# A change to a kernel

A Trainium2 kernel in Tile. Each change is traced through the code before it is run; then its result is given, and at the end why.

## The inputs

From the reference program:

~~~python
D_MODEL = 1024
BATCH = 1
SEQ = 256
DEPTH = 2
MEM_LEN = 256
LRU_WIDTH = D_MODEL // 2
LRU_BLOCKS = 8
LRU_BLOCK_DIM = LRU_WIDTH // LRU_BLOCKS
LRU_CONV = 4
LRU_C = 8.0
NSA_HEADS = 8
NSA_KV_HEADS = 2
HEAD_DIM = 64
CMP_LEN = 32
CMP_STRIDE = 16
CMP_HIDDEN = 128
SEL_BLOCK = 64
SEL_TOP = 16
WINDOW = 512
NSA_QBLOCK = 64
ROPE_THETA = 500000.0
ROT_DIM = HEAD_DIM // 4
SC_WIDTH = D_MODEL
SC_CONV = 3
XA_HEADS = 4
XA_HEAD_DIM = D_MODEL // XA_HEADS
N_GROUPS = 4
EXPERTS_PER_GROUP = 4
N_EXPERTS = N_GROUPS * EXPERTS_PER_GROUP
TOP_K = 2
D_EXPERT = D_MODEL // 2
EPS = 1e-6
NEG = -1e30
FORCE = 1e9
N_EVEN = (DEPTH + 1) // 2
N_ODD = DEPTH // 2
MIX_WIDTH = LRU_WIDTH + NSA_HEADS * HEAD_DIM
EVEN_SPLITS = (LRU_WIDTH, LRU_WIDTH, NSA_HEADS * HEAD_DIM) + (NSA_KV_HEADS * HEAD_DIM,) * 6 + (NSA_HEADS * 3,)
EVEN_PROJ = int(sum(EVEN_SPLITS))
EVEN_OFFSETS = tuple(int(o) for o in np.cumsum(EVEN_SPLITS)[:-1])
kernel_name = 'hybrid_rglru_nsa_shortconv_hmoe'
~~~

The reference program's inputs, by name, type and shape:

~~~text
x: float32 [1, 256, 1024]
mem: float32 [1, 256, 1024]
positions: int32 [1, 256]
norm_mix: float32 [2, 1024]
norm_xattn: float32 [2, 1024]
norm_mem: float32 [2, 1024]
norm_ffn: float32 [2, 1024]
norm_final: float32 [1024]
even_w_in: float32 [1, 1024, 2328]
even_w_out: float32 [1, 1024, 1024]
lru_conv_w: float32 [1, 4, 512]
lru_conv_b: float32 [1, 512]
lru_w_r: float32 [1, 8, 64, 64]
lru_b_r: float32 [1, 512]
lru_w_i: float32 [1, 8, 64, 64]
lru_b_i: float32 [1, 512]
lru_lambda: float32 [1, 512]
nsa_cmp_pos_k: float32 [1, 32, 64]
nsa_cmp_w1_k: float32 [1, 2048, 128]
nsa_cmp_w2_k: float32 [1, 128, 64]
nsa_cmp_pos_v: float32 [1, 32, 64]
nsa_cmp_w1_v: float32 [1, 2048, 128]
nsa_cmp_w2_v: float32 [1, 128, 64]
odd_w_in: float32 [1, 1024, 3072]
odd_conv_w: float32 [1, 3, 1024]
odd_w_out: float32 [1, 1024, 1024]
xa_wq: float32 [2, 1024, 1024]
xa_wk: float32 [2, 1024, 1024]
xa_wv: float32 [2, 1024, 1024]
xa_wo: float32 [2, 1024, 1024]
moe_w_group: float32 [2, 1024, 4]
moe_b_group: float32 [2, 4]
moe_w_expert: float32 [2, 1024, 16]
moe_b_expert: float32 [2, 16]
moe_w_gate: float32 [2, 16, 1024, 512]
moe_w_up: float32 [2, 16, 1024, 512]
moe_w_down: float32 [2, 16, 512, 1024]
~~~

## The kernel

This version passes the check below. Parts that the changes do not touch are left out, as marked.

~~~python
from contextlib import ExitStack, nullcontext
import numpy as np
import concourse.bass as bass
import concourse.tile as tile
from concourse import mybir
from concourse._compat import with_exitstack
F32 = mybir.dt.float32
F32R = mybir.dt.float32r
BF16 = mybir.dt.bfloat16
I32 = mybir.dt.int32
AF = mybir.ActivationFunctionType
ALU = mybir.AluOpType
AX = mybir.AxisListType
PSUM = bass.MemoryType.PSUM
D = 1024
T = 256
TT = 2
J = 8
NEG = -1e30
EPS = 1e-6
NE = 16
DE = 512
CAP = 64
NX = 7
C_GELU = 0.7978845608028654
A_GELU = 0.044715
def bits(v, n):
    m, e = np.frexp(v)
    return float(np.ldexp(np.floor(np.ldexp(m, n)), int(e) - n))
def pieces(v, n, count):
    out = []
    for _ in range(count - 1):
        p = bits(v, n)
        out.append(p)
        v -= p
    out.append(float(np.float32(v)))
    return out
TWO_PI = pieces(6.283185307179586476925286766559, 10, 5)
INV_FREQ = [float(v) for v in (500000.0 ** (-np.arange(8) / 8.0)).astype(np.float32)]
@with_exitstack
def hybrid_trunk_kernel(ctx: ExitStack, tc: tile.TileContext, x, mem, positions, norm_mix, norm_xattn,
# ... lines 42 to 47 left out
    V, S, P, G = nc.vector, nc.scalar, nc.tensor, nc.gpsimd
    const = ctx.enter_context(tc.tile_pool(name="const", bufs=1))
    act8 = ctx.enter_context(tc.tile_pool(name="act8", bufs=4))
    kvp = ctx.enter_context(tc.tile_pool(name="kvp", bufs=1))
    spl = ctx.enter_context(tc.tile_pool(name="spl", bufs=3))
    sm = ctx.enter_context(tc.tile_pool(name="sm", bufs=2))
    wpool = ctx.enter_context(tc.tile_pool(name="wpool", bufs=6))
    psum = {t: ctx.enter_context(tc.tile_pool(name="ps" + t, bufs=n, space=PSUM))
            for t, n in (("A", 3), ("B", 2), ("C", 2), ("O", 1))}
    mctx = ExitStack()
    mix = mctx.enter_context(tc.tile_pool(name="mix", bufs=1))
    def bank(tag, name="ps"):
        return psum[tag].tile([128, 512], F32, tag=tag, name=name + tag)
    def busy(w, src, n):
        ps = bank("O", "busy")
        for _ in range(n):
            P.matmul(ps[:, 0:src.free_size()], w, src, start=True, stop=True)
    def b8(name, dt=F32):
        return act8.tile([128, 2048], dt, tag="b8", name=name)
    def x8(shape, name, dt=F32):
        return extra.tile(shape, dt, tag="x", name=name)
    def first(n=4000):
        return tc.high_priority(offset=n)
    ones_b = const.tile([128, 128], BF16, name="ones_b")
    V.memset(ones_b, 1.0)
    busy(ones_b, ones_b[:, None, :].to_broadcast([128, 4, 128]), 16)
    h = const.tile([128, TT, D], F32, name="h")
    for tt in range(TT):
        nc.sync.dma_start(h[:, tt, :], x[0, tt * 128:(tt + 1) * 128, :])
    jp = mix.tile([128, 128], I32, name="jp")
    G.iota(jp, pattern=[[1, 128]], base=0, channel_multiplier=-1)
    ident = const.tile([128, 128], F32, name="ident")
    V.tensor_scalar(ident, jp, 0.0, None, op0=ALU.is_equal)
    ident_b = mix.tile([128, 128], BF16, name="ident_b")
    V.tensor_copy(ident_b, ident)
    caus_b = mix.tile([128, 128], BF16, name="caus_b")
    V.tensor_scalar(caus_b, jp, 0.0, NEG, op0=ALU.is_gt, op1=ALU.mult)
    upper_b = const.tile([128, 128], BF16, name="upper_b")
    V.tensor_scalar(upper_b, jp, 0.0, None, op0=ALU.is_gt)
    iota64 = const.tile([128, CAP], F32, name="iota64")
    G.iota(iota64, pattern=[[1, CAP]], base=1, channel_multiplier=0, allow_small_or_imprecise_dtypes=True)
    earlier = const.tile([128, 4, 4], F32, name="earlier")
    G.iota(earlier, pattern=[[1, 4], [-1, 4]], base=0, channel_multiplier=0, allow_small_or_imprecise_dtypes=True)
    V.tensor_scalar(earlier, earlier, 0.0, None, op0=ALU.is_gt)
    cm_i = mix.tile([128, TT, 15], F32, name="cm_i")
    G.iota(cm_i, pattern=[[128, TT], [-16, 15]], base=-31, channel_multiplier=1,
           allow_small_or_imprecise_dtypes=True)
    cm01 = mix.tile([128, TT, 15], F32, name="cm01")
    V.tensor_scalar(cm01, cm_i, 0.0, None, op0=ALU.is_ge)
    cmneg = mix.tile([128, TT, 15], F32, name="cmneg")
    V.tensor_scalar(cmneg, cm_i, 0.0, NEG, op0=ALU.is_lt, op1=ALU.mult)
    two_id = const.tile([128, 20], F32, name="two_id")
    V.tensor_add(two_id, ident[:, 0:20], ident[:, 64:84])
    mhalf = const.tile([128, 2], F32, name="mhalf")
    V.memset(mhalf, -0.5)
    gains = {}
    def load_gain(nm, src, l):
        t = const.tile([128, J], F32, name=f"{nm}{l}")
        nc.sync.dma_start(t, src[l].rearrange("(p j) -> p j", j=J))
        gains[nm, l] = t
    rows = mix.tile([88, 128], F32, name="rows")
# ... lines 109 to 122 left out
    def load_router(l):
        t = const.tile([128, J, 20], F32, name=f"wr{l}")
        nc.sync.dma_start(t[:, :, 0:4], moe_w_group[l].rearrange("(p j) e -> p j e", j=J))
        nc.sync.dma_start(t[:, :, 4:20], moe_w_expert[l].rearrange("(p j) e -> p j e", j=J))
        wr.append(t)
        b = const.tile([128, 20], F32, name=f"rb{l}")
        nc.sync.dma_start(b[:, 0:4], moe_b_group[l:l + 1, :].broadcast_to([128, 4]))
        nc.sync.dma_start(b[:, 4:20], moe_b_expert[l:l + 1, :].broadcast_to([128, 16]))
        rb.append(b)
        G.tensor_mul(t, t, gains["ffn", l][:, :, None].to_broadcast([128, J, 20]))
    def square_sum(src, acc, eng):
        junk = (sm if eng == "S" else mix).tile([128, 512], BF16, name="junk" + eng, tag="junk" + eng, bufs=1)
        if eng == "S":
            S.activation(junk, src, AF.Square, accum_out=acc)
        else:
            V.scalar_tensor_tensor(junk, src, 1.0, src, op0=ALU.mult, op1=ALU.mult, accum_out=acc)
    def sumsq(src, engs="SV"):
        ss = sm.tile([128, 2, TT], F32, name="ss")
        for tt in range(TT):
            for half in range(2):
                square_sum(src[:, tt, half * 512:(half + 1) * 512], ss[:, half, tt:tt + 1], engs[half])
        return ss
    ss_of_h = []
    def h_add(tt, half, ps, ss=None):
        hs = h[:, tt, half * 512:(half + 1) * 512]
        V.tensor_add(hs, hs, ps)
        if ss is not None:
            square_sum(hs, ss[:, half, tt:tt + 1], "S")
    def new_ss():
        ss = sm.tile([128, 2, TT], F32, name="ss2")
        ss_of_h.append(ss)
        return ss
    def rstd_of(ss):
        ms = sm.tile([128, TT], F32, name="ms")
        V.tensor_add(ms, ss[:, 0, :], ss[:, 1, :])
        V.tensor_scalar(ms, ms, 1.0 / D, EPS, op0=ALU.mult, op1=ALU.add)
        rs = sm.tile([128, TT], F32, name="rs")
        G.tensor_tensor(rs, ms, mhalf, op=ALU.pow)
        return rs
    def norm_T(src, ss, g, name, xs, tags="BC"):
        rs = rstd_of(ss)
        V.tensor_scalar(xs[:, 0, :], src[:, 0, :], rs[:, 0:1], None, op0=ALU.mult)
# ... lines 165 to 179 left out
    def wtile(shape, name="w"):
        return wpool.tile(shape, F32, tag="w", name=name)
    def load_cols(w2d, c0, n, jlo, jn):
        t = wtile([128, jn, n])
        nc.sync.dma_start(t, w2d.rearrange("(p j) n -> p j n", j=J)[:, jlo:jlo + jn, c0:c0 + n])
        return t
    def load_blk(w2d, c0, n, klo, kn):
        t = wtile([128, kn, n])
        nc.sync.dma_start(t, w2d.rearrange("(k p) n -> p k n", p=128)[:, klo:klo + kn, c0:c0 + n])
        return t
    def split(t):
        a, n = t.shape[1], t.shape[2]
        hi = spl.tile([128, a, n], F32R, tag="hi", name="hi")
        lo = spl.tile([128, a, n], F32R, tag="lo", name="lo")
        S.copy(hi, t)
        V.tensor_sub(lo, t, hi.bitcast(F32))
        return hi, lo
    def unit_splits(t):
        n = t.shape[2]
        per = 1024 // n
        out = []
        for s0 in range(0, t.shape[1], per):
            hi, lo = split(t[:, s0:s0 + per, :])
            out += [(hi[:, jj], lo[:, jj]) for jj in range(per)]
        return out
    def proj_T(loads, xh, xl, ps):
        for load, k0 in loads:
            parts = unit_splits(load())
            for tt in range(TT):
                sl = slice(tt * 128, (tt + 1) * 128)
                for jj, (hi, lo) in enumerate(parts):
                    k = k0 + jj
                    P.matmul(ps[tt], xh[:, k, sl], hi, start=(k == 0), stop=False)
                    P.matmul(ps[tt], xh[:, k, sl], lo, start=False, stop=False)
                    P.matmul(ps[tt], xl[:, k, sl], hi, start=False, stop=(k == J - 1))
            yield
    def proj_F(loads, xh, xl, ps):
        for load, k0 in loads:
# ... lines 218 to 237 left out
            yield
    def col_loads(w2d, c0, n=512):
        if n == 256:
            return [(lambda: load_cols(w2d, c0, n, 0, 8), 0)]
        return [(lambda j0=j0: load_cols(w2d, c0, n, j0, 4), j0) for j0 in (0, 4)]
    def blk_loads(w2d, c0):
        return [(lambda k0=k0: load_blk(w2d, c0, 512, k0, 4), k0) for k0 in (0, 4)]
    def gen_F(w2d, c0, n, xh, xl, use):
        ps = [bank("A", "F").rearrange("p (f t) -> p f t", f=2) for _ in range(n // 256)]
        for last, _ in enumerate(proj_F(col_loads(w2d, c0, n), xh, xl, ps)):
            if last == (0 if n == 256 else 1):
                for i, b in enumerate(ps):
                    use(i, b)
            yield
    def gen_T(loads, xh, xl, use):
        ps = [bank("A", "T") for _ in range(TT)]
        for last, _ in enumerate(proj_T(loads, xh, xl, ps)):
            if last == 1:
                for tt in range(TT):
                    use(tt, ps[tt])
            yield
    def run(gen, n=10 ** 6):
        for _ in range(n):
            if next(gen, 0) == 0:
                return
    kv_tiles = {}
    def gen_kv(l):
        m = kvp.tile([128, 2048], F32, tag="VM", name=f"mem{l}").rearrange("p (t d) -> p t d", t=TT)
        for tt in range(TT):
# ... lines 267 to 269 left out
        KT = kvp.tile([128, J, T], F32, tag="KT", name="KT")
        for half in range(2):
            def use(i, b):
                S.copy(KT[:, half * 4 + 2 * i:half * 4 + 2 * i + 2, :], b)
            yield from gen_F(xa_wk[l], half * 512, 512, mh, ml, use)
        VM = kvp.tile([128, TT, D], F32, tag="VM", name="VM")
        kv_tiles[l] = KT, VM
        for half in range(2):
            def use(tt, b):
                S.copy(VM[:, tt, half * 512:(half + 1) * 512], b)
            yield from gen_T(col_loads(xa_wv[l], half * 512), mh, ml, use)
    def out_proj(loads_of, xh, xl):
        ss = new_ss()
        for half in range(2):
            def use(tt, b):
                h_add(tt, half, b, ss)
            run(gen_T(loads_of(half), xh, xl, use))
    def cross_attn(l, kv, n_before, n_mid):
# ... lines 288 to 292 left out
            def use(i, b):
                S.copy(qT[:, half * 4 + 2 * i:half * 4 + 2 * i + 2, :], b)
            run(gen_F(xa_wq[l], half * 512, 512, xh, xl, use))
        run(kv, n_mid)
        KT, VM = kv_tiles[l]
        Pt = x8([128, TT, 4, T], "Pt")
        PT = x8([128, 2, 4, T], "PT")
        scale = 1.0 / 16.0
        units = [(tt, hp) for tt in range(TT) for hp in range(2)]
        sco = {}
        def score(u):
            tt, hp = units[u]
            s = sco[u] = bank("B", "s").rearrange("p (h m) -> p h m", h=2)
            for hh in range(2):
                hd = 2 * hp + hh
                for k in range(2):
                    P.matmul(s[:, hh, :], qT[:, 2 * hd + k, tt * 128:(tt + 1) * 128], KT[:, 2 * hd + k, :],
                             start=(k == 0), stop=(k == 1))
        with first():
            score(0)
            score(1)
            for u, (tt, hp) in enumerate(units):
                s = sco.pop(u)
                mx = sm.tile([128, 2], F32, name="xmx")
                V.tensor_reduce(mx, s, axis=AX.X, op=ALU.max)
                nm = sm.tile([128, 2], F32, name="xnm")
                V.tensor_scalar(nm, mx, -scale, None, op0=ALU.mult)
                su = sm.tile([128, 2], F32, name="xsu")
# ... lines 321 to 323 left out
                rc = sm.tile([128, 2], F32, name="xrc")
# ... lines 325 to 347 left out
    def route(mp, l, hT, rs, between):
        lg_ps = bank("C", "lg")[:, 0:T]
        lgT = mp.tile([128, T], F32, name="lgT", tag="s2", bufs=3)
# ... lines 351 to 360 left out
        for tt in range(TT):
            P.matmul(lp[:, tt, :], lgT[:, tt * 128:(tt + 1) * 128], two_id, start=True, stop=True)
        busy(ident, lgT, 8)
        def small(name, *shape):
            return sm.tile([128] + list(shape), F32, name=name, bufs=1)
        NG = 5 * TT
        lo = small("lo", NG, 4)
        for tt in range(TT):
# ... lines 369 to 371 left out
        scratch = mp.tile([128, 512], F32, name="scratch", tag="s2", bufs=3)
        above, ties = (scratch[:, i * 160:(i + 1) * 160].rearrange("p (g e f) -> p g e f", e=4, f=4) for i in (0, 1))
        V.tensor_tensor(ties, a, b, op=ALU.is_equal)
        V.tensor_mul(ties, ties, earlier[:, None, :, :].to_broadcast([128, NG, 4, 4]))
        V.tensor_tensor(above, a, b, op=ALU.is_gt)
        V.tensor_add(above, above, ties)
        rank = small("rank", NG, 4)
        V.tensor_reduce(rank, above, axis=AX.X, op=ALU.add)
        one, s12 = small("one", NG, 4), small("s12", NG, 4)
        V.tensor_scalar(one, rank, 0.0, None, op0=ALU.is_equal)
        V.tensor_scalar(s12, rank, 1.0, None, op0=ALU.is_le)
        def experts(x):
            return x.rearrange("p (t g) e -> p t g e", t=TT)[:, :, 1:5, :]
        def group_of(x):
            return x.rearrange("p (t g) e -> p t g e", t=TT)[:, :, 0, :]
        shape = [128, TT, 4, 4]
        gsel = group_of(one)[:, :, :, None].to_broadcast(shape)
        selb = sm.tile([128, TT, NE], BF16, name="selb", bufs=1)
# ... lines 390 to 396 left out
        posm = small("posm", TT, NE)
        V.scalar_tensor_tensor(posm, cps[:, 0:2, :], 1.0, selb, op0=ALU.add, op1=ALU.mult)
        m1, m2 = small("m1", NG), small("m2", NG)
        V.tensor_reduce(m1, lo, axis=AX.X, op=ALU.max)
# ... lines 401 to 407 left out
        V.tensor_reduce(m2, second, axis=AX.X, op=ALU.add)
        gs = small("gs", TT)
        V.tensor_reduce(gs, gx, axis=AX.X, op=ALU.add)
# ... lines 411 to 414 left out
        V.tensor_scalar(wa, m2, 1.0, None, op0=ALU.add)
# ... lines 416 to 422 left out
        G.tensor_add(two, two, first_w)
        gate = small("gate", TT, NE)
        G.tensor_tensor(gate.rearrange("p t (g e) -> p t g e", g=4), experts(two), gsel, op=ALU.mult)
        cmax = small("cmax", 1)
        V.tensor_reduce(cmax, cps[:, 2, :], axis=AX.X, op=ALU.max)
        over = sm.tile([128, 1], I32, name="over", bufs=1)
        V.tensor_scalar(over, cmax, float(-CAP), None, op0=ALU.add)
        return gate, posm, over
    def dispatch(mp, l, xs, gate, posm, e0, n):
        Pm = mp.tile([128, TT, n, CAP], F32R, name="Pm", tag="s2", bufs=3)
        PG = mp.tile([128, TT, n, CAP], F32, name="PG", tag="s2", bufs=3)
        for tt in range(TT):
            V.tensor_tensor(Pm[:, tt], iota64[:, None, :].to_broadcast([128, n, CAP]),
                            posm[:, tt, e0:e0 + n, None].to_broadcast([128, n, CAP]), op=ALU.is_equal)
            G.tensor_tensor(PG[:, tt], Pm[:, tt].bitcast(F32),
                            gate[:, tt, e0:e0 + n, None].to_broadcast([128, n, CAP]), op=ALU.mult)
        N = n * CAP
        Xg = [mp.tile([128, J, 128], F32, name="XgT", tag="XgT", bufs=2) for _ in range(n // 2)]
        per = 512 // N
        def gather(lo, hi):
            for j0 in range(lo, hi, per):
                ps = bank("B", "g").rearrange("p (j s) -> p j s", j=per)
                for jj in range(per):
                    i = 0
                    for tt in range(TT):
                        for part in xs:
                            P.matmul(ps[:, jj, :], part[:, tt, :, j0 + jj],
                                     Pm[:, tt].rearrange("p e s -> p (e s)"), start=(i == 0), stop=(i == 3))
                            i += 1
                for jj in range(per):
                    j = j0 + jj
                    for pi in range(n // 2):
                        src, g = ps[:, jj, pi * 128:(pi + 1) * 128], gains["ffn", l][:, j:j + 1]
                        if j % 2:
                            S.activation(Xg[pi][:, j, :], src, AF.Copy, scale=g)
                        else:
                            V.tensor_scalar(Xg[pi][:, j, :], src, g, None, op0=ALU.mult)
        pairs = [[X] for X in Xg]
        def rest():
            gather(J // 2, J)
            for pi in range(n // 2):
                PT = mp.tile([128, T], F32R, name="PT", bufs=2)
                gsl = mp.tile([128, 1], F32, name="gsl", bufs=3)
                pj = sm.tile([128, T], BF16, name="pj", tag="junkS", bufs=1)
                ptp = bank("C", "pt")[:, 0:T]
                for tt in range(TT):
                    P.transpose(ptp[:, tt * 128:(tt + 1) * 128],
                                PG[:, tt, 2 * pi:2 * pi + 2, :].rearrange("p e s -> p (e s)"), ident)
                V.tensor_scalar(PT, ptp, 0.0, None, op0=ALU.is_gt)
                S.activation(pj, ptp, AF.Copy, accum_out=gsl)
                pairs[pi] += [PT, gsl]
        gather(0, J // 2)
        return pairs, rest
    DOWN = [(0, D, 0, 2), (0, D, 2, 2)]
    DOWN_LAST = [(0, 512, 0, 4), (512, 512, 0, 2), (512, 512, 2, 2)]
    DOWN_ROWS = [(c0, 512, j, 1) for c0 in (0, 512) for j in range(4)]
    def pair_chunks(l, e0, step, down):
        for w3 in (moe_w_gate[l], moe_w_up[l]):
            for j0 in range(0, J, step):
                for i in range(2):
                    yield [step, DE], w3[e0 + i].rearrange("(p j) f -> p j f", j=J)[:, j0:j0 + step, :]
        w3 = [moe_w_down[l][e0 + i].rearrange("(p j) n -> p j n", j=4) for i in range(2)]
        for c0, cn, j0, jn in down:
            for i in range(2):
                yield [jn, cn], w3[i][:, j0:j0 + jn, c0:c0 + cn]
    class Stream:
        def __init__(self, chunks, ring):
            self.chunks, self.ring, self.n, self.ready = chunks, ring, 0, []
            for _ in ring:
                self.load()
        def load(self):
            c = next(self.chunks, None)
            if c is None:
                return
# ... lines 497 to 501 left out
            for i, (pool, tag) in enumerate(slot):
                t = pool.tile([128, n, cols], F32, tag=tag, name="we")
# ... lines 504 to 506 left out
        def take(self, n):
            out, self.ready = self.ready[:n], self.ready[n:]
            return out
        def used(self, n):
            for _ in range(n):
                self.load()
    class Direct:
        def __init__(self, chunks, pool):
            self.chunks, self.pool = chunks, pool
        def take(self, n):
            t = self.pool.tile([128, n, 1, 512], F32, tag="XgT", name="wov", bufs=2)
            for i in range(n):
                nc.sync.dma_start(t[:, i], next(self.chunks)[1])
            return [[t[:, i, 0, :]] for i in range(n)]
        def used(self, n):
            pass
    def expert_pair(mp, stream, pair, step, cuts, ss=None, rest=None):
        XgT = pair[0]
        acc = {}
        for nm in "gu":
            acc[nm] = bank("A", "e" + nm)
            for j0 in range(0, J, step):
                with first() if rest else nullcontext():
                    ws = stream.take(2)
                    for jj in range(step):
                        j = j0 + jj
                        for i in range(2):
                            P.matmul(acc[nm][i * 64:(i + 1) * 64, :], XgT[:, j, i * 64:(i + 1) * 64], ws[i][jj],
                                     start=(j == 0), stop=(j == J - 1))
                    stream.used(2)
                    if rest:
                        rest()
                        rest = None
        PT, gsl = pair[1:]
        hs = mp.tile([128, DE], F32, name="hs", tag="s2", bufs=3)
        S.activation(hs, acc["g"], AF.Tanh, scale=0.5)
        V.scalar_tensor_tensor(hs, hs, 1.0, acc["g"], op0=ALU.add, op1=ALU.mult)
        V.scalar_tensor_tensor(hs, hs, 0.5, acc["u"], op0=ALU.mult, op1=ALU.mult)
        hp = bank("C", "h").rearrange("p (j s) -> p j s", j=4)
        h4 = hs.rearrange("p (f j) -> p f j", j=4)
        for j in range(4):
            P.transpose(hp[:, j, :], h4[:, :, j], ident)
        hT = mp.tile([128, 4, 128], F32, name="hT", tag="s2", bufs=3)
        S.copy(hT, hp)
        py = [bank("A", "ey"), bank("O", "ey")]
        def down(nh, j, i, w):
            P.matmul(py[nh][i * 64:(i + 1) * 64, :], hT[:, j, i * 64:(i + 1) * 64], w,
                     start=(j == 0), stop=(j == 3))
        def back(nh):
            yh = mp.tile([128, 512], F32R, name="yh", tag="s2", bufs=3)
            yl = mp.tile([128, 512], F32R, name="yl", tag="s2", bufs=3)
            S.activation(yh, py[nh], AF.Copy, scale=gsl)
            V.scalar_tensor_tensor(yl, py[nh], gsl, yh.bitcast(F32), op0=ALU.mult, op1=ALU.subtract)
            for tt in range(TT):
                po = bank("B", "po")
                ts_ = slice(tt * 128, (tt + 1) * 128)
                P.matmul(po, PT[:, ts_], yh, start=True, stop=False)
                P.matmul(po, PT[:, ts_], yl, start=False, stop=True)
                h_add(tt, nh, po, ss)
        for c0, cn, j0, jn in cuts:
            ws = stream.take(2)
            halves = range(c0 // 512, (c0 + cn) // 512)
            for jj in range(jn):
                for nh in halves:
                    for i in range(2):
                        down(nh, j0 + jj, i, ws[i][jj][:, nh * 512 - c0:nh * 512 - c0 + 512])
            stream.used(2)
            if j0 + jn == 4:
                for nh in halves:
                    back(nh)
    def moe(l, ring, fill=None, n_fill=0):
        with ExitStack() as mctx:
            mp = mctx.enter_context(tc.tile_pool(name=f"moe{l}", bufs=1, reuse_waits="tile"))
            if fill is not None:
                run(fill, n_fill)
            stream = Stream((c for e in range(0, NE, 2) for c in pair_chunks(l, e, 4, DOWN_LAST if e == NE - 2 else DOWN)), ring)
            with first():
                rs = rstd_of(ss_of_h[-1])
                hT = [mp.tile([128, J // 2, T], F32, name="hTr", tag="XgT", bufs=2) for _ in range(2)]
                s4 = h.rearrange("p t (a j) -> p t a j", j=J)
                for jp2 in range(J // 2):
                    ps = bank("BC"[jp2 % 2], "n").rearrange("p (j t) -> p j t", j=2)
                    for jj in range(2):
                        for tt in range(TT):
                            P.transpose(ps[:, jj, tt * 128:(tt + 1) * 128], s4[:, tt, :, 2 * jp2 + jj], ident)
                    (S.copy if jp2 % 2 else V.tensor_copy)(hT[jp2 // 2][:, jp2 % 2 * 2:jp2 % 2 * 2 + 2, :], ps)
                xsh = b8("xsh", F32R).rearrange("p (t d) -> p t d", t=TT)
                xsl = b8("xsl", F32R).rearrange("p (t d) -> p t d", t=TT)
                V.tensor_scalar(xsh[:, 0, :], h[:, 0, :], rs[:, 0:1], None, op0=ALU.mult)
                S.activation(xsh[:, 1, :], h[:, 1, :], AF.Copy, scale=rs[:, 1:2])
                def low_part():
                    V.scalar_tensor_tensor(xsl[:, 0, :], h[:, 0, :], rs[:, 0:1], xsh[:, 0, :].bitcast(F32),
                                           op0=ALU.mult, op1=ALU.subtract)
                    for c in (slice(0, 512), slice(512, D)):
                        t = mp.tile([128, 512], F32, name="xt", tag="s2", bufs=3)
                        S.activation(t, h[:, 1, c], AF.Copy, scale=rs[:, 1:2])
                        G.tensor_sub(xsl[:, 1, c], t, xsh[:, 1, c].bitcast(F32))
                xs = [t.rearrange("p t (a j) -> p t a j", j=J) for t in (xsh, xsl)]
                gate, posm, over = route(mp, l, hT, rs, low_part)
                posm2 = sm.tile([128, TT, NE], F32, name="posm2", bufs=1)
                G.tensor_copy(posm2, posm)
            for q in range(4):
                if q == 3:
                    n_over = nc.values_load(over[0:1, 0:1])
                    with tc.If(n_over > 0):
                        with tc.For_i(0, 3, 1):
                            V.tensor_scalar(posm2, posm2, float(-CAP), None, op0=ALU.add)
                            rest = Direct((c for e in range(0, NE, 2) for c in pair_chunks(l, e, 1, DOWN_ROWS)), mp)
                            for e in range(0, NE, 2):
                                pairs, last_part = dispatch(mp, l, xs, gate, posm2, e, 2)
                                last_part()
                                expert_pair(mp, rest, pairs[0], 1, DOWN_ROWS)
                with first(4000 if q == 0 else 1000):
                    pairs, last_part = dispatch(mp, l, xs, gate, posm, 4 * q, 4)
                    if q:
                        last_part()
                for pi, pair in enumerate(pairs):
                    last = q == 3 and pi == 1
                    expert_pair(mp, stream, pair, 4, DOWN_LAST if last else DOWN, new_ss() if last else None,
                                last_part if q == pi == 0 else None)
    def even_mixer(kv_fill):
        w = even_w_in[0]
        load_gain("mix", norm_mix, 0)
        xh, xl = norm_T(h, sumsq(h), gains["mix", 0], "x", kvp.tile([128, TT, D], F32, tag="KT", name="xs"))
        Xp = mix.tile([128, 2, 2, 128], F32, name="Xp")
        def use_kc(i, ps):
            for kv in range(2):
                for g in range(2):
                    for par in range(2):
                        (V.tensor_copy if par else S.copy)(Xp[par * 64:(par + 1) * 64, kv, g, :],
                                                           ps[g * 64:(g + 1) * 64, kv, par::2])
        run(gen_F(w, 1536, 256, xh, xl, use_kc))
        wgl = mix.tile([128, J, 24], F32, name="wgl")
        nc.sync.dma_start(wgl, w.rearrange("(p j) n -> p j n", j=J)[:, :, 2304:2328])
        load_rows()
        pos_i = mix.tile([128, TT], I32, name="pos_i")
        nc.sync.dma_start(pos_i, positions[0].rearrange("(t p) -> p t", p=128))
        w2 = {}
        for nm, src in (("k", nsa_cmp_w2_k), ("v", nsa_cmp_w2_v)):
            t = mix.tile([128, 64], F32, name=f"w2{nm}")
            nc.sync.dma_start(t, src[0])
            w2[nm] = t
        kv_tm = mix.tile([128, TT, 512], F32, name="kv_tm")
        run(gen_T(col_loads(w, 1792), xh, xl, lambda tt, b: S.copy(kv_tm[:, tt, :], b)))
        glh = mix.tile([128, J, 24], F32R, name="glh")
        gll = mix.tile([128, J, 24], F32R, name="gll")
# ... lines 653 to 659 left out
        glT = mix.tile([24, T], F32, name="glT")
# ... lines 661 to 671 left out
        pf = mix.tile([128, TT], F32, name="pf", bufs=1)
        V.tensor_copy(pf, pos_i)
        def t16(name):
            return mix.tile([128, TT, 8], F32, name=name, bufs=1)
# ... lines 676 to 680 left out
        def rint(o, i, sc):
            V.tensor_scalar(o, i, sc, magic, op0=ALU.mult, op1=ALU.add)
            V.tensor_scalar(o, o, -magic, None, op0=ALU.add)
# ... lines 684 to 686 left out
        def red(kk, f):
            V.scalar_tensor_tensor(r, kk, -f, r, op0=ALU.mult, op1=ALU.add)
# ... lines 689 to 703 left out
        V.tensor_tensor(kt, kt, r, op=ALU.max)
        V.tensor_scalar(kt, kt, -1.0, 1.5707963267948966, op0=ALU.mult, op1=ALU.add)
        S.activation(cs, kt, AF.Sin)
        q_tm = mix.tile([128, TT, 512], F32, name="q_tm", tag="qtm")
        def use_q(tt, b):
            S.copy(q_tm[:, tt, :].rearrange("p (hh g d) -> p g hh d", g=2, hh=4),
                   b.rearrange("p (g hh d) -> p g hh d", g=2, hh=4))
        run(gen_T(col_loads(w, 1024), xh, xl, use_q))
        kcT = mix.tile([128, 15], F32, name="kcT")
        vc = mix.tile([15, 2, 64], F32, name="vc")
        for kv in range(2):
            Xq = mix.tile([128, 16, 2, 15], F32, name="Xq", tag="Pu", bufs=2)
# ... lines 716 to 725 left out
            hcT = mix.tile([128, 30], F32, name="hcT")
            t1 = mix.tile([128, 30], F32, name="ht1")
# ... lines 728 to 745 left out
        qr = mix.tile([128, TT, 512], F32, name="qr", tag="qr")
        G.tensor_copy(qr.rearrange("p t (h d) -> p (t h) d", d=64)[:, :, 16:],
                      q_tm.rearrange("p t (h d) -> p (t h) d", d=64)[:, :, 16:])
        rt = [mix.tile([128, 8, 8], F32, name=f"rt{i}", bufs=1) for i in range(4)]
        def rope(srcs, dsts, tt, n):
            a, b = srcs
            shp = [128, n, 8]
            c_b = cs[:, tt, None, :].to_broadcast(shp)
            s_b = sn[:, tt, None, :].to_broadcast(shp)
            tl = [t[:, 0:n, :] for t in rt]
            V.tensor_mul(tl[0], a, c_b)
            V.tensor_mul(tl[1], b, s_b)
            V.tensor_mul(tl[2], b, c_b)
            V.tensor_mul(tl[3], a, s_b)
            V.tensor_sub(dsts[0], tl[0], tl[1])
            V.tensor_add(dsts[1], tl[2], tl[3])
        qnT = mix.tile([128, 4, T], F32, name="qnT")
        qrT = mix.tile([128, 4, T], F32, name="qrT")
        kT = mix.tile([128, 2, T], F32, name="kT")
        for tt in range(TT):
# ... lines 766 to 781 left out
        gates = mix.tile([128, TT, 8, 3], F32, name="gates")
        gp = bank("C", "tp")[:, 0:48]
        for tt in range(TT):
            P.transpose(gp[:, tt * 24:(tt + 1) * 24], glT[:, tt * 128:(tt + 1) * 128], ident[0:24, 0:24])
        gates2 = gates.rearrange("p t h b -> p (t h b)")
        S.activation(gates2, gp, AF.Tanh, scale=0.5)
        V.tensor_scalar(gates2, gates2, 0.5, 0.5, op0=ALU.mult, op1=ALU.add)
        xlr = mix.tile([128, 4, T + 3], F32, name="xlr", tag="xlr")
# ... lines 790 to 792 left out
        on = mix.tile([128, 4, T], F32, name="on")
        for tt in range(TT):
            ts_ = slice(tt * 128, (tt + 1) * 128)
            O4 = bank("O", "O").rearrange("p (h t) -> p h t", h=4)
            Pc = mix.tile([128, 2, 4, 15], F32, name="Pc")
# ... lines 798 to 804 left out
            mx = mix.tile([128, 8], F32, name="cmx", bufs=2)
# ... lines 806 to 808 left out
            su = mix.tile([128, 8], F32, name="csu", bufs=2)
# ... lines 810 to 814 left out
            for g in range(2):
# ... lines 816 to 818 left out
                PcT = mix.tile([15, 4, 128], F32, name="PcT", tag="PTu", bufs=2)
# ... lines 820 to 822 left out
            N = 128 * (tt + 1)
            units = [(br, h0) for br in range(2) for h0 in range(0, 4, nh)]
            for ui, (br, h0) in enumerate(units):
                Pu = mix.tile([128, 2, nh, N], F32, name="Pu", tag="Pu", bufs=2)
# ... lines 827 to 835 left out
                mx = mix.tile([128, 2, nh], F32, name="smx", tag="smx", bufs=2)
                for g in range(2):
                    V.tensor_reduce(mx[:, g, :], ss[g], axis=AX.X, op=ALU.max)
                nm = mix.tile([128, 2, nh], F32, name="snm", tag="snm", bufs=2)
                V.tensor_scalar(nm, mx, -sc, None, op0=ALU.mult)
                su = mix.tile([128, 2, nh], F32, name="ssu", tag="ssu", bufs=2)
# ... lines 842 to 848 left out
                for g in range(2):
# ... lines 850 to 854 left out
                    PT = mix.tile([128, tt + 1, nh, 128], F32, name="PTu", tag="PTu", bufs=2)
# ... lines 856 to 862 left out
        def t4(name):
            return mix.tile([128, 4], F32, name=name, bufs=1)
        ax, y, z, z2, pl, sp2 = (t4(n) for n in ("spa", "spy", "spz", "spz2", "spp", "sp2"))
        V.tensor_scalar(ax, lam, -1.0, None, op0=ALU.mult)
        V.tensor_tensor(y, ax, lam, op=ALU.min)
        ee = t4("spe")
        V.memset(ee, 2.718281828459045)
        G.tensor_tensor(y, ee, y, op=ALU.pow)
        V.tensor_scalar(z, y, 2.0, None, op0=ALU.add)
# ... lines 872 to 879 left out
        V.tensor_scalar(ax, ax, 0.0, None, op0=ALU.max)
        V.scalar_tensor_tensor(sp2, z, 2.0, ax, op0=ALU.mult, op1=ALU.add)
        V.tensor_scalar(sp2, sp2, 2.0, None, op0=ALU.mult)
        hb = mix.tile([128, 8], F32, name="hb", bufs=1)
        V.tensor_scalar(hb, RT[:, 20:28], 0.5, None, op0=ALU.mult)
        bd = {}
        for nm, src in (("r", lru_w_r), ("i", lru_w_i)):
            t = mix.tile([128, 4, 128], F32, name=f"bd{nm}")
# ... lines 888 to 892 left out
        gel = mix.tile([128, 4, T], F32, name="gel")
        run(gen_F(w, 512, 512, xh, xl, lambda i, b: S.copy(gel[:, 2 * i:2 * i + 2, :], b)))
        xc = mix.tile([128, 4, T], F32, name="xc", tag="qr")
        tr = mix.tile([128, 4, T], F32, name="tr")
        ti = mix.tile([128, 4, T], F32, name="ti")
        rc = mix.tile([128, 4, T], F32, name="rc", tag="qtm")
        tg = mix.tile([128, 4, T], F32, name="tg", tag="xlr")
# ... lines 900 to 904 left out
        for b in range(4):
            ps = bank("A", "lg").rearrange("p (f t) -> p f t", f=2)
            for i, nm in enumerate("ri"):
                P.matmul(ps[:, i, :], bd[nm][:, b, :], xc[:, b, :], start=True, stop=True)
            for i, dst in enumerate((tr, ti)):
                S.activation(dst[:, b, :], ps[:, i, :], AF.Tanh, bias=hb[:, 4 * i + b:4 * i + b + 1], scale=0.5)
            S.activation(tr[:, b, :], tr[:, b, :], AF.Tanh, bias=sp2[:, b:b + 1], scale=sp2[:, b:b + 1])
            G.tensor_scalar(rc[:, b, :], tr[:, b, :], 1.0, None, op0=ALU.add)
            V.reciprocal(rc[:, b, :], rc[:, b, :])
            G.tensor_mul(tr[:, b, :], tr[:, b, :], rc[:, b, :])
            G.tensor_mul(rc[:, b, :], rc[:, b, :], tr[:, b, :])
            V.scalar_tensor_tensor(ti[:, b, :], ti[:, b, :], 1.0, xc[:, b, :], op0=ALU.add, op1=ALU.mult)
            G.tensor_scalar(tr[:, b, :], tr[:, b, :], -2.0, 1.0, op0=ALU.mult, op1=ALU.add)
        S.activation(tg, gel, AF.Square)
        G.tensor_scalar(tg, tg, A_GELU, 1.0, op0=ALU.mult, op1=ALU.add)
        G.tensor_mul(tg, tg, gel)
        S.activation(tg, tg, AF.Tanh, scale=C_GELU)
        G.tensor_scalar(tg, tg, 1.0, None, op0=ALU.add)
        G.tensor_mul(tg, tg, gel)
        run(kv_fill, 2)
        S.activation(rc, rc, AF.Sqrt)
        yh = b8("yh", F32R).rearrange("p (f t) -> p f t", f=J)
        yl = b8("yl", F32R).rearrange("p (f t) -> p f t", f=J)
        for b in range(4):
            V.tensor_mul(ti[:, b, :], ti[:, b, :], rc[:, b, :])
            V.tensor_tensor_scan(xc[:, b, :], tr[:, b, :], ti[:, b, :], 0.0, op0=ALU.mult, op1=ALU.add)
            V.scalar_tensor_tensor(xc[:, b, :], xc[:, b, :], 0.5, tg[:, b, :], op0=ALU.mult, op1=ALU.mult)
            S.copy(yh[:, b, :], xc[:, b, :])
# ... lines 933 to 936 left out
        def loads(half):
            c0 = half * 512
            def attn_rows():
                b = wtile([128, 4, 512])
                for g in range(2):
                    nc.sync.dma_start(b[g * 64:(g + 1) * 64], even_w_out[0, 512 + g * 256:768 + g * 256, c0:c0 + 512]
                                      .rearrange("(k d) n -> d k n", d=64))
                return b
            return [(lambda: load_blk(even_w_out[0], c0, 512, 0, 4), 0), (attn_rows, 4)]
# ... lines 946 to 969 left out
            def use_b(i, ps):
                y2 = yc[:, 2 * i:2 * i + 2, :]
                fs = slice(4 * half + 2 * i, 4 * half + 2 * i + 2)
                V.tensor_mul(y2, y2, ps)
                S.copy(yh[:, fs, :], y2)
                V.tensor_sub(yl[:, fs, :], y2, yh[:, fs, :].bitcast(F32))
            run(gen_F(w, c0, 512, xh, xl, use_b))
        out_proj(lambda half: blk_loads(odd_w_out[0], half * 512), yh, yl)
    RT = const.tile([128, 88], F32, name="RT")
# ... lines 979 to 981 left out
    extra = ctx.enter_context(tc.tile_pool(name="extra", bufs=NX, reuse_waits="tile"))
    load_gain("xat", norm_xattn, 0)
    load_gain("ffn", norm_ffn, 0)
    load_router(0)
    cross_attn(0, kv0, 2, 2)
    x, b = [[(extra, "x")]], [[(act8, "b8")]]
    ring = (x * (NX - 3) + b + [[(kvp, "KT")]] + x * 2 + [[(kvp, "VM")]] + x + b + [[(wpool, "w")]] * 6
            + [[(spl, "hi"), (spl, "lo")]] * 3)
    moe(0, ring)
    load_gain("mem", norm_mem, 1)
    kv1 = gen_kv(1)
    load_gain("mix", norm_mix, 1)
    load_gain("xat", norm_xattn, 1)
    load_gain("ffn", norm_ffn, 1)
    load_router(1)
    odd_mixer(kv1, 1)
    cross_attn(1, kv1, 4, 4)
    moe(1, ring)
    with first():
        gf = extra.tile([128, D], F32, name="gf", tag="x")
        nc.sync.dma_start(gf, norm_final.rearrange("(a d) -> a d", a=1).broadcast_to([128, D]))
    hg = [spl.tile([128, D], F32, name="hg", tag=t) for t in ("hi", "lo")]
    quarters = [(half, tt, slice(half * 512, (half + 1) * 512)) for half in range(2) for tt in range(TT)]
    for n, (half, tt, sl) in enumerate(quarters):
        (V if n == 3 else G).tensor_mul(hg[tt][:, sl], h[:, tt, sl], gf[:, sl])
    rs = rstd_of(ss_of_h[-1])
    for half, tt, sl in quarters:
# ... lines 1009 to 1013 left out
_INS = ['x', 'mem', 'positions', 'norm_mix', 'norm_xattn', 'norm_mem', 'norm_ffn', 'norm_final', 'even_w_in',
# ... lines 1015 to 1018 left out
_OUTS = [((1, 256, 1024), 'float32')]
def kernel(**inputs):
# ... lines 1021 to 1024 left out
    for name in _INS:
        a = np.ascontiguousarray(inputs[name])
        arrays[f"in_{name}_dram"] = a
        args.append(nc.dram_tensor(f"in_{name}_dram", a.shape, mybir.dt.from_np(a.dtype), kind="ExternalInput").ap())
    for i, (shape, dtype) in enumerate(_OUTS):
        dt = mybir.dt.from_np(np.dtype(dtype))
        args.append(nc.dram_tensor(f"out_{i}_dram", shape, dt, kind="ExternalOutput").ap())
# ... lines 1032 to 1036 left out
~~~

## The check

Each version is built for the chip and then run in the instruction-level simulator with its race detector on. The run must end, and the outputs must be finite and agree with the reference within bounds. A version can fail by a data race, a semaphore race, a deadlock, NaN or inf, wrong values, a read of memory that it has not written, or a refusal by the build. The simulator fills memory that was never written with NaN and refuses most reads of bytes that still belong to an earlier tile. Tile gives a tile its slot at its first write; tiles of one tag take their slots in the order in which the code first writes them, while other ready work may be reordered; a deadlock over slots is found when the kernel is built. The race detector takes semaphore waits and drains, with what follows from them, as order. Queue order serves between TensorE's matmuls and transposes, except in the row-tile case below; on another engine it does not order a compute instruction's write after an earlier compute instruction's read, whatever the distance. It also counts as data races, when nothing orders them, two engines on one PSUM bank and 32-partition quadrant, reads included; two matmuls from different row tiles of one tiling mode into one bank and quadrant; and two Pool instructions in which different Q7 cores both read or both write the same 16 partitions, the cores being counted from each operand's start partition. A wait on an engine's compute instruction covers its earlier compute instructions. Most reads of SBUF or PSUM bytes last written under another tensor's name are refused, padding included.

## Change 1, to the kernel above

~~~diff
--- before.py
+++ after.py
@@ -7,6 +7,7 @@
 F32 = mybir.dt.float32
 F32R = mybir.dt.float32r
 BF16 = mybir.dt.bfloat16
+F16 = mybir.dt.float16
 I32 = mybir.dt.int32
 AF = mybir.ActivationFunctionType
 ALU = mybir.AluOpType
@@ -22,6 +23,8 @@
 DE = 512
 CAP = 64
 NX = 7
+SCALE = 1024.0
+BREAK = 4
 C_GELU = 0.7978845608028654
 A_GELU = 0.044715
 def bits(v, n):
@@ -129,7 +132,9 @@
         nc.sync.dma_start(b[:, 0:4], moe_b_group[l:l + 1, :].broadcast_to([128, 4]))
         nc.sync.dma_start(b[:, 4:20], moe_b_expert[l:l + 1, :].broadcast_to([128, 16]))
         rb.append(b)
-        G.tensor_mul(t, t, gains["ffn", l][:, :, None].to_broadcast([128, J, 20]))
+        g = gains["ffn", l]
+        G.tensor_mul(t, t, g[:, :, None].to_broadcast([128, J, 20]))
+        G.tensor_scalar(g, g, 1.0 / SCALE, None, op0=ALU.mult)
     def square_sum(src, acc, eng):
         junk = (sm if eng == "S" else mix).tile([128, 512], BF16, name="junk" + eng, tag="junk" + eng, bufs=1)
         if eng == "S":
@@ -429,12 +434,12 @@
         V.tensor_scalar(over, cmax, float(-CAP), None, op0=ALU.add)
         return gate, posm, over
     def dispatch(mp, l, xs, gate, posm, e0, n):
-        Pm = mp.tile([128, TT, n, CAP], F32R, name="Pm", tag="s2", bufs=3)
+        Pm = mp.tile([128, TT, n, CAP], F16, name="Pm", tag="s2", bufs=3)
         PG = mp.tile([128, TT, n, CAP], F32, name="PG", tag="s2", bufs=3)
         for tt in range(TT):
             V.tensor_tensor(Pm[:, tt], iota64[:, None, :].to_broadcast([128, n, CAP]),
                             posm[:, tt, e0:e0 + n, None].to_broadcast([128, n, CAP]), op=ALU.is_equal)
-            G.tensor_tensor(PG[:, tt], Pm[:, tt].bitcast(F32),
+            G.tensor_tensor(PG[:, tt], Pm[:, tt],
                             gate[:, tt, e0:e0 + n, None].to_broadcast([128, n, CAP]), op=ALU.mult)
         N = n * CAP
         Xg = [mp.tile([128, J, 128], F32, name="XgT", tag="XgT", bufs=2) for _ in range(n // 2)]
@@ -477,14 +482,23 @@
     DOWN_LAST = [(0, 512, 0, 4), (512, 512, 0, 2), (512, 512, 2, 2)]
     DOWN_ROWS = [(c0, 512, j, 1) for c0 in (0, 512) for j in range(4)]
     def pair_chunks(l, e0, step, down):
+        parts = []
         for w3 in (moe_w_gate[l], moe_w_up[l]):
-            for j0 in range(0, J, step):
-                for i in range(2):
-                    yield [step, DE], w3[e0 + i].rearrange("(p j) f -> p j f", j=J)[:, j0:j0 + step, :]
+            parts.append([([step, DE], w3[e0 + i].rearrange("(p j) f -> p j f", j=J)[:, j0:j0 + step, :])
+                          for j0 in range(0, J, step) for i in range(2)])
         w3 = [moe_w_down[l][e0 + i].rearrange("(p j) n -> p j n", j=4) for i in range(2)]
-        for c0, cn, j0, jn in down:
-            for i in range(2):
-                yield [jn, cn], w3[i][:, j0:j0 + jn, c0:c0 + cn]
+        parts.append([([jn, cn], w3[i][:, j0:j0 + jn, c0:c0 + cn]) for c0, cn, j0, jn in down for i in range(2)])
+        return parts
+    def chunks_in_turn(l):
+        for e in range(0, NE, 2):
+            yield from sum(pair_chunks(l, e, 1, DOWN_ROWS), [])
+    def chunks_ahead(l):
+        down = []
+        for n in range(NE // 2):
+            gate, up, next_down = pair_chunks(l, 2 * n, 4, DOWN_LAST if n == NE // 2 - 1 else DOWN)
+            yield from down + gate + up if n == BREAK else gate + down + up
+            down = next_down
+        yield from down
     class Stream:
         def __init__(self, chunks, ring):
             self.chunks, self.ring, self.n, self.ready = chunks, ring, 0, []
@@ -537,17 +551,21 @@
                     if rest:
                         rest()
                         rest = None
+                if nm == "g" and j0 + step in (J // 2, J):
+                    yield
         PT, gsl = pair[1:]
         hs = mp.tile([128, DE], F32, name="hs", tag="s2", bufs=3)
         S.activation(hs, acc["g"], AF.Tanh, scale=0.5)
         V.scalar_tensor_tensor(hs, hs, 1.0, acc["g"], op0=ALU.add, op1=ALU.mult)
         V.scalar_tensor_tensor(hs, hs, 0.5, acc["u"], op0=ALU.mult, op1=ALU.mult)
+        yield
         hp = bank("C", "h").rearrange("p (j s) -> p j s", j=4)
         h4 = hs.rearrange("p (f j) -> p f j", j=4)
         for j in range(4):
             P.transpose(hp[:, j, :], h4[:, :, j], ident)
         hT = mp.tile([128, 4, 128], F32, name="hT", tag="s2", bufs=3)
         S.copy(hT, hp)
+        yield
         py = [bank("A", "ey"), bank("O", "ey")]
         def down(nh, j, i, w):
             P.matmul(py[nh][i * 64:(i + 1) * 64, :], hT[:, j, i * 64:(i + 1) * 64], w,
@@ -579,7 +597,7 @@
             mp = mctx.enter_context(tc.tile_pool(name=f"moe{l}", bufs=1, reuse_waits="tile"))
             if fill is not None:
                 run(fill, n_fill)
-            stream = Stream((c for e in range(0, NE, 2) for c in pair_chunks(l, e, 4, DOWN_LAST if e == NE - 2 else DOWN)), ring)
+            stream = Stream(chunks_ahead(l), ring)
             with first():
                 rs = rstd_of(ss_of_h[-1])
                 hT = [mp.tile([128, J // 2, T], F32, name="hTr", tag="XgT", bufs=2) for _ in range(2)]
@@ -590,40 +608,62 @@
                         for tt in range(TT):
                             P.transpose(ps[:, jj, tt * 128:(tt + 1) * 128], s4[:, tt, :, 2 * jp2 + jj], ident)
                     (S.copy if jp2 % 2 else V.tensor_copy)(hT[jp2 // 2][:, jp2 % 2 * 2:jp2 % 2 * 2 + 2, :], ps)
-                xsh = b8("xsh", F32R).rearrange("p (t d) -> p t d", t=TT)
-                xsl = b8("xsl", F32R).rearrange("p (t d) -> p t d", t=TT)
-                V.tensor_scalar(xsh[:, 0, :], h[:, 0, :], rs[:, 0:1], None, op0=ALU.mult)
-                S.activation(xsh[:, 1, :], h[:, 1, :], AF.Copy, scale=rs[:, 1:2])
+                xsb = act8.tile([128, 2, TT, D], F16, tag="b8", name="xs")
+                xsh, xsl = xsb[:, 0], xsb[:, 1]
+                rsx = sm.tile([128, TT], F32, name="rsx")
+                V.tensor_scalar(rsx, rs, SCALE, None, op0=ALU.mult)
+                V.tensor_scalar(xsh[:, 0, :], h[:, 0, :], rsx[:, 0:1], None, op0=ALU.mult)
+                S.activation(xsh[:, 1, :], h[:, 1, :], AF.Copy, scale=rsx[:, 1:2])
                 def low_part():
-                    V.scalar_tensor_tensor(xsl[:, 0, :], h[:, 0, :], rs[:, 0:1], xsh[:, 0, :].bitcast(F32),
+                    V.scalar_tensor_tensor(xsl[:, 0, :], h[:, 0, :], rsx[:, 0:1], xsh[:, 0, :],
                                            op0=ALU.mult, op1=ALU.subtract)
                     for c in (slice(0, 512), slice(512, D)):
                         t = mp.tile([128, 512], F32, name="xt", tag="s2", bufs=3)
-                        S.activation(t, h[:, 1, c], AF.Copy, scale=rs[:, 1:2])
-                        G.tensor_sub(xsl[:, 1, c], t, xsh[:, 1, c].bitcast(F32))
-                xs = [t.rearrange("p t (a j) -> p t a j", j=J) for t in (xsh, xsl)]
+                        S.activation(t, h[:, 1, c], AF.Copy, scale=rsx[:, 1:2])
+                        G.tensor_sub(xsl[:, 1, c], t, xsh[:, 1, c])
+                xs = [xsb[:, i].rearrange("p t (a j) -> p t a j", j=J) for i in range(2)]
                 gate, posm, over = route(mp, l, hT, rs, low_part)
                 posm2 = sm.tile([128, TT, NE], F32, name="posm2", bufs=1)
                 G.tensor_copy(posm2, posm)
-            for q in range(4):
-                if q == 3:
-                    n_over = nc.values_load(over[0:1, 0:1])
-                    with tc.If(n_over > 0):
-                        with tc.For_i(0, 3, 1):
-                            V.tensor_scalar(posm2, posm2, float(-CAP), None, op0=ALU.add)
-                            rest = Direct((c for e in range(0, NE, 2) for c in pair_chunks(l, e, 1, DOWN_ROWS)), mp)
-                            for e in range(0, NE, 2):
-                                pairs, last_part = dispatch(mp, l, xs, gate, posm2, e, 2)
-                                last_part()
-                                expert_pair(mp, rest, pairs[0], 1, DOWN_ROWS)
-                with first(4000 if q == 0 else 1000):
-                    pairs, last_part = dispatch(mp, l, xs, gate, posm, 4 * q, 4)
-                    if q:
-                        last_part()
-                for pi, pair in enumerate(pairs):
-                    last = q == 3 and pi == 1
-                    expert_pair(mp, stream, pair, 4, DOWN_LAST if last else DOWN, new_ss() if last else None,
-                                last_part if q == pi == 0 else None)
+            def overflow():
+                n_over = nc.values_load(over[0:1, 0:1])
+                with tc.If(n_over > 0):
+                    with tc.For_i(0, 3, 1):
+                        V.tensor_scalar(posm2, posm2, float(-CAP), None, op0=ALU.add)
+                        rest = Direct(chunks_in_turn(l), mp)
+                        for e in range(0, NE, 2):
+                            pairs, last_part = dispatch(mp, l, xs, gate, posm2, e, 2)
+                            last_part()
+                            run(expert_pair(mp, rest, pairs[0], 1, DOWN_ROWS))
+            def experts():
+                for q in range(4):
+                    with first() if q == 0 else nullcontext():
+                        pairs, last_part = dispatch(mp, l, xs, gate, posm, 4 * q, 4)
+                        if q:
+                            last_part()
+                    for pi, pair in enumerate(pairs):
+                        last = q == 3 and pi == 1
+                        yield expert_pair(mp, stream, pair, 4, DOWN_LAST if last else DOWN, new_ss() if last else None,
+                                          last_part if q == pi == 0 else None)
+            pairs = experts()
+            cur = next(pairs)
+            run(cur, 3)
+            for n in range(1, NE // 2):
+                if n == BREAK:
+                    run(cur)
+                    overflow()
+                    cur = next(pairs)
+                    run(cur, 3)
+                    continue
+                nxt = next(pairs)
+                if n % 2:
+                    run(nxt, 1)
+                run(cur, 1)
+                run(nxt, 1 + (n + 1) % 2)
+                run(cur)
+                run(nxt, 1)
+                cur = nxt
+            run(cur)
     def even_mixer(kv_fill):
         w = even_w_in[0]
         load_gain("mix", norm_mix, 0)
@@ -880,6 +920,8 @@
         V.tensor_scalar(ax, ax, 0.0, None, op0=ALU.max)
         V.scalar_tensor_tensor(sp2, z, 2.0, ax, op0=ALU.mult, op1=ALU.add)
         V.tensor_scalar(sp2, sp2, 2.0, None, op0=ALU.mult)
+        sp4 = t4("sp4")
+        V.tensor_scalar(sp4, sp2, -2.0, None, op0=ALU.mult)
         hb = mix.tile([128, 8], F32, name="hb", bufs=1)
         V.tensor_scalar(hb, RT[:, 20:28], 0.5, None, op0=ALU.mult)
         bd = {}
@@ -908,13 +950,11 @@
                 P.matmul(ps[:, i, :], bd[nm][:, b, :], xc[:, b, :], start=True, stop=True)
             for i, dst in enumerate((tr, ti)):
                 S.activation(dst[:, b, :], ps[:, i, :], AF.Tanh, bias=hb[:, 4 * i + b:4 * i + b + 1], scale=0.5)
-            S.activation(tr[:, b, :], tr[:, b, :], AF.Tanh, bias=sp2[:, b:b + 1], scale=sp2[:, b:b + 1])
-            G.tensor_scalar(rc[:, b, :], tr[:, b, :], 1.0, None, op0=ALU.add)
-            V.reciprocal(rc[:, b, :], rc[:, b, :])
-            G.tensor_mul(tr[:, b, :], tr[:, b, :], rc[:, b, :])
-            G.tensor_mul(rc[:, b, :], rc[:, b, :], tr[:, b, :])
+            S.activation(rc[:, b, :], tr[:, b, :], AF.Tanh, bias=sp2[:, b:b + 1], scale=sp2[:, b:b + 1])
+            S.activation(tr[:, b, :], tr[:, b, :], AF.Exp, bias=sp4[:, b:b + 1], scale=sp4[:, b:b + 1])
             V.scalar_tensor_tensor(ti[:, b, :], ti[:, b, :], 1.0, xc[:, b, :], op0=ALU.add, op1=ALU.mult)
-            G.tensor_scalar(tr[:, b, :], tr[:, b, :], -2.0, 1.0, op0=ALU.mult, op1=ALU.add)
+            for _ in range(2):
+                V.scalar_tensor_tensor(rc[:, b, :], tr[:, b, :], 1.0, rc[:, b, :], op0=ALU.add, op1=ALU.mult)
         S.activation(tg, gel, AF.Square)
         G.tensor_scalar(tg, tg, A_GELU, 1.0, op0=ALU.mult, op1=ALU.add)
         G.tensor_mul(tg, tg, gel)
@@ -922,7 +962,7 @@
         G.tensor_scalar(tg, tg, 1.0, None, op0=ALU.add)
         G.tensor_mul(tg, tg, gel)
         run(kv_fill, 2)
-        S.activation(rc, rc, AF.Sqrt)
+        S.activation(rc, rc, AF.Sqrt, scale=0.25)
         yh = b8("yh", F32R).rearrange("p (f t) -> p f t", f=J)
         yl = b8("yl", F32R).rearrange("p (f t) -> p f t", f=J)
         for b in range(4):
@@ -985,7 +1025,7 @@
     load_router(0)
     cross_attn(0, kv0, 2, 2)
     x, b = [[(extra, "x")]], [[(act8, "b8")]]
-    ring = (x * (NX - 3) + b + [[(kvp, "KT")]] + x * 2 + [[(kvp, "VM")]] + x + b + [[(wpool, "w")]] * 6
+    ring = (x * (NX - 3) + b + [[(kvp, "KT")]] + x * 2 + [[(kvp, "VM")]] + x + b * 2 + [[(wpool, "w")]] * 6
             + [[(spl, "hi"), (spl, "lo")]] * 3)
     moe(0, ring)
     load_gain("mem", norm_mem, 1)
~~~

### Trace

1. The hunks in order.
- `F16`, `SCALE = 1024.0` and `BREAK = 4` are added.
- `load_router`: the ffn gain `g` is scaled in place by 1/1024 on GpSimd.
- `dispatch`: `Pm` (tag s2) becomes F16, and GpSimd reads it without a bitcast.
- `pair_chunks` returns three lists. `chunks_in_turn` and `chunks_ahead` set the weight order.
- `expert_pair` becomes a generator, with yields after half of g, after g, after `hs` and after `hT`.
- `moe`: the stream uses `chunks_ahead`. `xsh` and `xsl` become halves of one F16 b8 tile scaled by `rsx`. Pairs are interleaved, which touches PSUM A(3), B, C, O and tags s2(3), XgT(2), PT(2), gsl(3). The overflow block moves to n = 4.
- `even_mixer`: `sp4` is new, the gate math uses Tanh and Exp, and Sqrt gets scale 0.25.
- `ring` gains one b8 slot.

2. Does the scale cancel? `xsh` is fp16(h·rs·1024). It overflows only if a normalised value exceeds 64, and a row of 1024 values with unit RMS is bounded by 32, giving 32768 < 65504. The gather multiplies by `gains["ffn", l]`, now g/1024. The router weights take g first: `G.tensor_mul(t, t, g...)` precedes `G.tensor_scalar(g, g, ...)`, a write after read on one tile, which Tile tracks. Both start at partition 0, so the cores match. Each layer has its own gain tile, scaled once. The high and low fp16 parts carry about 22 bits. Part of `route` is left out; its printed lines use `hT` and `rs`, unscaled.

3. Operand legality. The gather matmul has F16 stationary and F16 moving operands and writes fp32 to PSUM. The stationary column step is J = 8 elements, inside the −1023..1024 range that the Trainium skill, "TensorE: Matmul & The Clock Gate", gives for fast weight load. The 0/1 values of `Pm` are exact in F16. The F16 writes by V, S and G go to SBUF, so the narrow-PSUM-write rule is not touched. `xsb` is 2·2·1024·2 = 8192 bytes, equal to a b8 slot of 2048·4.

4. Who writes `xsb`? `xsh[:,0]` comes from V and `xsh[:,1]` from S. `xsl[:,0]` and both column halves of `xsl[:,1]` come from `low_part`, which `route` receives as `between`. All four quarters are written under the name "xs" before `dispatch`.

5. b8 count. Before: 2 (xsh, xsl) + 2 ring slots = 4. After: 1 + 3 = 4, equal to `bufs=4`. The ring has 4+1+1+2+1+1+2+6+3 = 21 slots. Part of `load` is left out.

6. Is the LRU algebra kept? With t = tanh(s) and s = sp2·(tr+1), the old a is 1 − 2t/(1+t) = (1−t)/(1+t) = e^(−2s). The new a is Exp(sp4·tr + sp4) with sp4 = −2·sp2, which is the same. The old rc is t/(1+t)². Since 1+a = 2/(1+t), the new t(1+a)²·0.25 is t/(1+t)². `rc` reads `tr` before Exp overwrites it, an edge Tile draws. The new Exp has a table error of up to 187 ULP over [-10,10], about 2e-5 relative on a, which is small.

7. Generator stops with step 4: Y1 after j0=0 of g, Y2 after j0=4, Y3 after `hs`, Y4 after `hT`, then the down part. `run` gets None from a yield, and `None == 0` is false, so it continues.
- Start: pair 0 runs to Y3 and takes gate0, up0.
- n=1: nxt to Y1 (gate1 ×2), cur to Y4, nxt 1 + 2%2 = 1 step to Y2 (gate1 ×2), cur finishes (down0), nxt to Y3 (up1).
- n=2: dispatch q1, cur to Y4, nxt 1 + 3%2 = 2 steps (gate2), down1, up2.
- n=4: down3, overflow, gate4, up4.
- n=7, then `run(cur)`: gate7, down6, up7, down7.

`chunks_ahead` parses as `(down+gate+up) if n == BREAK else (gate+down+up)`, which matches each trip. Pair 7 uses `DOWN_LAST` on both sides: 6 chunks, 3 cuts of 2.

8. Can bank A (3 slots) deadlock? First writes run g0, u0, g1, ey0, u1, g2, ey1, u2.
- g1 takes the third slot.
- ey0 needs g0 or u0, whose readers are the `hs` ops traced before Y3.
- u1 takes the other of those two.
- g2 comes while ey0 (read by `back`, traced earlier) is freed; live are g2 and then ey1, since g1 and u1 are released by hs1.

No more than 3 are live at any trace point. The O bank ey is read by `back(1)` before the next pair writes it.

9. Tag s2 (3 slots). At the start `Pm0` and `PG0` are live until `rest()`, which runs inside j0=0 of g0, so both are freed before hs0.
- n=1: hs0, hT0; then yh, yl, with hs0 dead after the transposes, so hT0+yh+yl = 3. In `DOWN`, both `back` calls follow the last cut, and the second yh/yl wait on po matmuls already traced.
- n=2: hs1 is live, plus Pm1 and PG1 = 3. All readers of Pm1 and PG1 (the GpSimd multiply into PG, gather, transposes) are traced inside `next(pairs)`, the last of them through `last_part()`, before hT1.
- `DOWN_LAST`: hT7, yh, yl = 3; `back(0)` frees its pair before `back(1)`.

No allocation waits on a later reader.

10. Tags XgT, PT, gsl at n=2. Xg for pairs 2 and 3 needs both slots, and Xg0 and Xg1 were last read by up0 and up1, already traced. gsl: 1, 2, 3 live = 3, with gsl0 freed in `back` of pair 0. PT is `mp.tile([128, T], F32R, name="PT", bufs=2)`. `rest` writes PT for pair 2 and PT for pair 3. PT0 was last read by pair 0's `back`, traced at n=1, so PT2 takes that slot. PT1 is read only in `back` of pair 1, `P.matmul(po, PT[:, ts_], yh...)`, traced at `run(cur)` after the dispatch. So PT1, PT2 and PT3 are live over 2 slots, and the write `V.tensor_scalar(PT, ptp, ...)` for PT3 must wait for pair 1's `back`.

11. Is that wait a cycle? Tile may reorder other ready work, so the question is whether pair 1's tail depends on the PT3 write.
- PT3 reads `ptp`, a C bank. C has 2 slots: ptp for pair 2, ptp for pair 3, then hp1. ptp2 is freed once PT2 and gsl2 are written, so hp1 gets it while ptp3 stays held.
- hT1 needs an s2 slot. PG1's last reader is the ptp3 transposes and Pm1's is the gather; neither needs PT3.
- ey1 (A, O), yh, yl and po (B) do not depend on PT3; gsl3 has its own slot.
- No other C tile is needed before `back` of pair 1; hp2 comes later.

Pair 1 completes, PT1 is released, PT3 is written. The wait resolves by reordering on VectorE. n=6 repeats this with PT5, PT6, PT7.

12. The overflow block at n=4 follows `run(cur)`, so pair 3 is complete and XgT, s2, PT and the A banks are free at its entry. PT3 was written before pair 3's `back`. `chunks_in_turn` gives gate, up, down at step 1, the old order. `new_ss()` now runs earlier, at `next(pairs)`, but it is written only in pair 7's `back`, after pair 6's adds to `h`.

13. Weighing. Numerics, operand types, stream order and slot counts close. No fault is certain. The riskiest new access is the PT write for the second pair of groups q=1 and q=3, three live tiles on two slots. It is closed because pair 1's tail gets the C slot that `ptp` of pair 2 frees once both `V.tensor_scalar(PT, ptp, 0.0, None, op0=ALU.is_gt)` and the activation into `gsl` have read it. If the scheduler did not hoist that tail, the build would report a deadlock. A low-precision refusal of the F16 writes ranks second. The forecast is a pass.

Verdict before the run: it passes the check (chance of passing: 66 in 100).

### Result

The version passed the check.

## Why change 1 passed

A near version deadlocked:

~~~text
DeadlockException: Deadlock detected!
Tile Pm_3615 (needed by I-3601, BassTileConditionalBlock from kernel.py::629) is waiting for a slot of tag 's2' of pool 'moe0' (bufs=3); only 1 of that tag's slots is held (by hs_3590), but this control-flow block can't start until as many are free as its body uses.
Tile we_5428 (needed by I-5429, InstDMACopy from kernel.py::517) is waiting for a slot of tag 'KT' of pool 'kvp' (bufs=1); all of that tag's slots are held by we_3396.
Tile we_5430 (needed by I-5431, InstDMACopy from kernel.py::517) is waiting for a slot of tag 'x' of pool 'extra' (bufs=7); all of that tag's slots are held by we_3408, we_3410, we_3422, we_3539, we_3574, we_3576, we_3586.
[cut]
~~~

From that version to this one:

~~~diff
--- before.py
+++ after.py
@@ -25,4 +25,5 @@
 NX = 7
 SCALE = 1024.0
+BREAK = 4
 C_GELU = 0.7978845608028654
 A_GELU = 0.044715
@@ -494,7 +495,7 @@
     def chunks_ahead(l):
         down = []
-        for e in range(0, NE, 2):
-            gate, up, next_down = pair_chunks(l, e, 4, DOWN_LAST if e == NE - 2 else DOWN)
-            yield from gate + down + up
+        for n in range(NE // 2):
+            gate, up, next_down = pair_chunks(l, 2 * n, 4, DOWN_LAST if n == NE // 2 - 1 else DOWN)
+            yield from down + gate + up if n == BREAK else gate + down + up
             down = next_down
         yield from down
@@ -637,5 +638,5 @@
             def experts():
                 for q in range(4):
-                    with first(4000 if q == 0 else 1000):
+                    with first() if q == 0 else nullcontext():
                         pairs, last_part = dispatch(mp, l, xs, gate, posm, 4 * q, 4)
                         if q:
@@ -649,10 +650,15 @@
             run(cur, 3)
             for n in range(1, NE // 2):
-                if n == 6:
+                if n == BREAK:
+                    run(cur)
                     overflow()
+                    cur = next(pairs)
+                    run(cur, 3)
+                    continue
                 nxt = next(pairs)
-                run(nxt, 1)
+                if n % 2:
+                    run(nxt, 1)
                 run(cur, 1)
-                run(nxt, 1)
+                run(nxt, 1 + (n + 1) % 2)
                 run(cur)
                 run(nxt, 1)
~~~

The tightest place is the entry of `tc.If(n_over > 0)`. The deciding rule comes from the message: a control-flow block cannot start until as many slots of a tag are free as its body uses.

The body runs `expert_pair`, where `hT`, `yh` and `yl` are live together, which takes all 3 slots of s2.

The near version called `overflow()` at `n == 6` with no `run(cur)` before it. Pair 5 had stopped at the yield after `hs`, and the transposes that read `hs` were traced after the block. `hs_3590` is likely that tile. The block (I-3601) waited for the slot, and the slot's release waited behind the block. The `we` loads on KT and x likely stall as a consequence, because nothing consumes the ring.

Here `if n == BREAK: run(cur)` finishes pair 3 before `overflow()`, so no s2 tile is open. `down + gate + up if n == BREAK` keeps the weight stream in the new order of use: down3, gate4, up4. The kernel before the change was protected because `expert_pair` ran whole before the block. The same drain at n = 6 is not run.

The trace in hindsight. The forecast was right. Step 12 decided it: the block "follows `run(cur)`", so s2 is free at entry. Step 2 overstates one point: the printed lines of `route` only name `hT` and `rs` as parameters, and the lines that use them are left out. Step 13 ranked the PT wait as the riskiest place, while the near version broke at the block entry that step 12 closed in one sentence. The PT overlap of steps 10 and 11 (three tiles, two slots, at n = 2 and n = 6) is present in this version, and the build resolved it. The F16 refusal did not occur. Step 4 rested on the left-out call of `between` in `route`, step 5 on the left-out part of `load`. The pass settles nothing about the chip.

To carry over. When interleaved generator stages surround a `tc.If` block, list the tiles still open at its entry for every tag the body uses. A tile that the body does not use, and whose readers are traced after the block and wait behind it, deadlocks the build if the body needs all of that tag's slots.
